# A change to a kernel

A Trainium2 kernel in Tile. Each change is traced through the code before it is run; then its result is given, and at the end why.

## The inputs

From the reference program:

~~~python
D_MODEL = 1024
BATCH = 1
SEQ = 512
DEPTH = 2
N_MIXERS = 2
N_POOL_LAYERS = (DEPTH + 1) // 2
N_ATTN_LAYERS = DEPTH // 2
ALPHA = (2.0 * DEPTH) ** 0.25
BETA = (8.0 * DEPTH) ** -0.25
LN_EPS = 1e-5
POOL_WINDOWS = (2, 4, 8, 16)
N_GROUPS = len(POOL_WINDOWS)
GROUP_W = D_MODEL // N_GROUPS
HEAD_DIM = 64
N_HEADS = D_MODEL // (2 * HEAD_DIM)
V_DIM = 2 * HEAD_DIM
D_ATTN = N_HEADS * V_DIM
Q_BLOCK = 128
NUM_BUCKETS = 32
MAX_EXACT = NUM_BUCKETS // 2
MAX_DISTANCE = 128
D_FF = ((int(math.ceil(8 * D_MODEL / 3)) + 255) // 256) * 256
kernel_name = "hybrid_pool_diffattn_deepnorm"
_drawn_inputs = setup_inputs
def setup_inputs(seed: int = 0) -> dict:
    key = jax.random.key(seed)
    ks = jax.random.split(key, 20)
    f32 = jnp.float32
    nrm = lambda k, s: jax.random.normal(k, s, f32)
    x = nrm(ks[0], (BATCH, SEQ, D_MODEL))
    pool_w = nrm(ks[1], (N_POOL_LAYERS, N_GROUPS, GROUP_W, GROUP_W)) * (GROUP_W ** -0.5) * BETA
    pool_scale = 1.0 + 0.02 * nrm(ks[2], (N_POOL_LAYERS, D_MODEL))
    w_qk = nrm(ks[3], (N_ATTN_LAYERS, D_MODEL, 2 * D_ATTN)) * (D_MODEL ** -0.5)
    w_v = nrm(ks[4], (N_ATTN_LAYERS, D_MODEL, D_ATTN)) * (D_MODEL ** -0.5) * BETA
    w_qkv = jnp.concatenate([w_qk, w_v], axis=-1)
    w_o = nrm(ks[5], (N_ATTN_LAYERS, D_ATTN, D_MODEL)) * (D_ATTN ** -0.5) * BETA
    lam_p = 0.1 * nrm(ks[6], (N_ATTN_LAYERS, 4, HEAD_DIM))
    subln_g = 1.0 + 0.02 * nrm(ks[7], (N_ATTN_LAYERS, V_DIM))
    rel_table = 0.5 * nrm(ks[8], (NUM_BUCKETS, N_HEADS))
    w_gate = nrm(ks[9], (DEPTH, D_MODEL, D_FF)) * (D_MODEL ** -0.5) * BETA
    w_up = nrm(ks[10], (DEPTH, D_MODEL, D_FF)) * (D_MODEL ** -0.5) * BETA
    w_down = nrm(ks[11], (DEPTH, D_FF, D_MODEL)) * (D_FF ** -0.5) * BETA
    ln_mix_g = 1.0 + 0.02 * nrm(ks[12], (DEPTH, D_MODEL))
    ln_mix_b = 0.02 * nrm(ks[13], (DEPTH, D_MODEL))
    ln_ffn_g = 1.0 + 0.02 * nrm(ks[14], (DEPTH, D_MODEL))
    ln_ffn_b = 0.02 * nrm(ks[15], (DEPTH, D_MODEL))
    return {"x": x, "pool_w": pool_w, "pool_scale": pool_scale, "w_qkv": w_qkv, "w_o": w_o,
            "lam_p": lam_p, "subln_g": subln_g, "rel_table": rel_table, "w_gate": w_gate,
            "w_up": w_up, "w_down": w_down, "ln_mix_g": ln_mix_g, "ln_mix_b": ln_mix_b,
            "ln_ffn_g": ln_ffn_g, "ln_ffn_b": ln_ffn_b}
def setup_inputs(seed=0):
    import zlib
    import numpy as np
    out = dict(_drawn_inputs(seed))
    spreads = {}
    factors = {'pool_scale': 8.0, 'subln_g': 8.0}
    for name, (base, spread) in spreads.items():
        noise = np.random.default_rng([zlib.crc32(name.encode()), seed]).standard_normal(out[name].shape)
        drawn = base * np.exp(spread * noise) if base else spread * noise
        out[name] = __import__('jax').numpy.asarray(drawn.astype(out[name].dtype))
    for name, factor in factors.items():
        out[name] = (out[name] * factor).astype(out[name].dtype)
    return out
~~~

## The kernel

This version passes the check below. Parts that the changes do not touch are left out, as marked.

~~~python
import math
from contextlib import ExitStack
import ml_dtypes
import numpy as np
import concourse.bass as bass
import concourse.tile as tile
from concourse import mybir
from concourse._compat import with_exitstack
from concourse.masks import make_identity
F32 = mybir.dt.float32
F32R = mybir.dt.float32r
BF16 = mybir.dt.bfloat16
AF = mybir.ActivationFunctionType
ALU = mybir.AluOpType
P = 128
S = 512
D = 1024
FF = 2816
DEPTH = 2
KB = D // P
SB = S // P
FB = FF // P
HEADS = 8
HD = 64
WINDOWS = (2, 4, 8, 16)
GW = D // 4
ALPHA = (2.0 * DEPTH) ** 0.25
EPS = 1e-5
LAMBDA_INIT = 0.8 - 0.6 * math.exp(-0.3 * 1)
NUM_BUCKETS = 32
MAX_EXACT = 16
MAX_DISTANCE = 128
MASKED = -1.0e30
LINE = 640
OFF = [0, 128, 384, 768]
AOFF = [896, 256, 640, 0]
AW = 1408
NSC = 1280
WBUFS = 6
RAWS = 5
HALF = FB // 2
DOWN = ("P1", "Q5", "P6", "Q3", "P7", "P2", "Q4")
SPLIT = (3, 4, 5, 6, 7, 8, 9, 10)
GATE = ("P1", "Q5", "P6", "Q3", "P7", "P2", "Q4")
PAIRS = [(0, 2), (2, 2), (4, 2), (6, 2), (8, 2), (10, 1)]
@with_exitstack
def trunk(ctx, tc, x, wall, pscale, lam_p, subln, table, lng, lnb, band, first, onehot, out):
    nc = tc.nc
    keep = ctx.enter_context(tc.tile_pool(name="keep", bufs=1))
    ps = ctx.enter_context(tc.tile_pool(name="ps", bufs=8, space=bass.MemoryType.PSUM))
    dram = ctx.enter_context(tc.tile_pool(name="dram", bufs=1, space=bass.MemoryType.DRAM))
    def bank(name):
        return ps.tile([P, 512], F32, tag="bank", name=name)
    xt = keep.tile([P, 2, 2, KB, 256], F32R, name="xt")
    def region(name):
        return keep.tile([P, 8192], F32R, tag="region", name=name)
    pooled = region("pooled").rearrange("p (i k t) -> p i k t", i=2, k=KB)
    ph, pl = pooled[:, 0], pooled[:, 1]
    def weight_pair(name):
        return tuple(
            keep.tile([P, 1024], F32R, tag=f"w{q}", name=f"{name}{q}", bufs=WBUFS) for q in "hl"
        )
    first_pair = weight_pair("pw0")
    res = keep.tile([P, SB, D], F32, name="res")
    def load_x(s):
        for d in range(2):
            c = slice(d * 512, (d + 1) * 512)
            nc.sync.dma_start(out=res[:, s, c], in_=x[s * P : (s + 1) * P, c])
    parts = {}
    raws = {}
    fetched = [0]
    divided = [0]
    total = wall.shape[0]
    def fetch(upto):
        while fetched[0] < min(upto, total):
            c = fetched[0]
            raws[c] = keep.tile([P, 1024], F32, tag="raw", name=f"raw{c}", bufs=RAWS)
            nc.sync.dma_start(out=raws[c], in_=wall[c])
            fetched[0] += 1
    def split(dst_h, dst_l, src, scale=1.0, low=None):
        if scale != 1.0:
            nc.scalar.mul(dst_h, src, scale)
            nc.vector.scalar_tensor_tensor(
                dst_l, src, scale, dst_h.bitcast(F32), op0=ALU.mult, op1=ALU.subtract
            )
        else:
            nc.scalar.copy(dst_h, src)
            (low or nc.vector).tensor_tensor(dst_l, src, dst_h.bitcast(F32), op=ALU.subtract)
    def ready(upto, low=None):
        while divided[0] < min(upto, total):
            c = divided[0]
            fetch(c + RAWS)
            h, l = weight_pair(f"w{c}")
            split(h, l, raws.pop(c), low=low)
            parts[c] = (h, l)
            divided[0] += 1
    def weights(c):
        ready(c + 1)
        return parts[c]
    def mm3(acc, a, b, start, stop):
        (ah, al), (bh, bl) = a, b
        nc.tensor.matmul(acc, ah, bh, start=start, stop=False)
        nc.tensor.matmul(acc, ah, bl, start=False, stop=False)
        nc.tensor.matmul(acc, al, bh, start=False, stop=stop)
    ident = keep.tile([P, P], F32, name="ident")
    mhalf = keep.tile([P, 1], F32, name="mhalf")
    eps_t = keep.tile([P, 1], F32, name="eps_t")
    gT = keep.tile([P, 2 * DEPTH, KB], F32, name="gT")
    bT = keep.tile([P, 2 * DEPTH, KB], F32, name="bT")
    def x_at(k, lo, hi):
        if hi - lo > 256:
            return tuple(xt[:, :, i, k, :] for i in range(2))
        a = lo // 256
        return tuple(xt[:, a, i, k, lo - 256 * a : hi - 256 * a] for i in range(2))
    def wide(acc, lo, hi):
        return acc.rearrange("p (a b) -> p a b", a=2) if hi - lo > 256 else acc[:, lo:hi]
    gbs = {}
    def load_gb(n):
        gb = keep.tile([P, 2, D], F32, tag="gb", name=f"gb{n}")
        nc.sync.dma_start(out=gb[:, 0, :], in_=lng[n : n + 1, :].broadcast_to([P, D]))
        nc.sync.dma_start(out=gb[:, 1, :], in_=lnb[n : n + 1, :].broadcast_to([P, D]))
        gbs[n] = gb
    def residual(s, d, acc, scale=ALPHA):
        z = res[:, s, d * 512 : (d + 1) * 512]
        nc.vector.scalar_tensor_tensor(z, z, scale, acc, op0=ALU.mult, op1=ALU.add)
    stats = {}
    def stat(n, s, d):
        if (n, s) not in stats:
            stats[n, s] = keep.tile([P, 2, 6], F32, tag="st", name=f"st{n}_{s}", bufs=4)
        nc.vector.bn_stats(stats[n, s][:, d, :], res[:, s, d * 512 : (d + 1) * 512])
    scales = {}
    def spread_of(n, s):
        mv = keep.tile([P, 2], F32, tag="mv", name=f"mv{n}_{s}", bufs=2)
        nc.vector.bn_aggr(mv, stats.pop((n, s)))
        rs = keep.tile([P, 1], F32, tag="rs", name=f"rs{n}_{s}", bufs=2)
        nc.gpsimd.tensor_scalar(rs, mv[:, 1:2], scalar1=EPS, scalar2=None, op0=ALU.add)
        nc.gpsimd.tensor_tensor(rs, rs, mhalf, op=ALU.pow)
        scales[n, s] = (mv, rs)
    def norm(n, s, done=None):
        if (n, s) not in scales:
            spread_of(n, s)
        mv, rs = scales.pop((n, s))
        z = res[:, s, :]
        if not done:
            nc.vector.tensor_scalar(
                z, z, scalar1=mv[:, 0:1], scalar2=rs, op0=ALU.subtract, op1=ALU.mult
            )
            return
        gb = gbs[n]
        halves = [slice(d * 512, (d + 1) * 512) for d in range(2)]
        for c in halves:
            nc.vector.scalar_tensor_tensor(
                z[:, c], z[:, c], mv[:, 0:1], gb[:, 0, c], op0=ALU.subtract, op1=ALU.mult
            )
        for c in halves:
# ... lines 156 to 158 left out
            done(s, c)
    def affine(n, s):
        z = res[:, s, :]
        gb = gbs[n]
        nc.vector.tensor_tensor(z, z, gb[:, 0, :], op=ALU.mult)
        nc.vector.tensor_tensor(z, z, gb[:, 1, :], op=ALU.add)
    turns = {}
    def transposed(n, s):
        turns[n, s] = [bank(f"pt{n}_{s}_{i}") for i in range(2)]
        for kk in range(KB):
            nc.tensor.transpose(
                turns[n, s][kk // 4][:, kk % 4 * P : (kk % 4 + 1) * P],
                res[:, s, kk * P : (kk + 1) * P],
                ident,
            )
    def turned(n, s):
        for i, pt in enumerate(turns.pop((n, s))):
            y = keep.tile([P, 4, P], F32, tag="y", name=f"y{n}_{s}_{i}", bufs=2)
# ... lines 177 to 187 left out
    def turn(n, s):
        transposed(n, s)
        turned(n, s)
    lines = dram.tile([HEADS, LINE], F32, name="lines")
    ctx.enter_context(tc.manual_schedule())
    with tc.tile_pool(name="pool", bufs=1) as pp:
        scrow = pp.tile([1, D], F32, name="scrow")
        nc.scalar.dma_start(out=scrow, in_=pscale)
        fh = pp.tile([P, 4, 256], F32R, name="fh")
        bh = pp.tile([P, 4, 512], F32R, name="bh")
# ... lines 198 to 203 left out
        d0 = pp.tile([16, 4, 16], F32, name="d0")
# ... lines 205 to 211 left out
        tb = pp.tile([33, HEADS], F32, name="tb")
        nc.gpsimd.memset(tb, MASKED)
        nc.sync.dma_start(out=tb[:32, :], in_=table)
        oh_ = pp.tile([33, LINE], F32, name="oh_")
# ... lines 216 to 218 left out
        fl = pp.tile([P, 4, 256], F32R, name="fl")
        still = pp.tile([P, P], F32, name="still")
# ... lines 221 to 224 left out
        xnh, xnl = (
            xt[:, i].rearrange("p a k s -> p (a k s)").rearrange("p (s d) -> p s d", s=SB)
            for i in range(2)
        )
        def split_x(s, d, low=None):
            c = slice(d * 512, (d + 1) * 512)
            split(xnh[:, s, c], xnl[:, s, c], res[:, s, c], low=low)
        one = pp.tile([1, P], F32R, name="one")
        nc.vector.memset(one.bitcast(F32), 1.0)
        sch = pp.tile([1, D], F32R, name="sch")
        scl = pp.tile([1, D], F32R, name="scl")
# ... lines 236 to 246 left out
        def scale_weights(c):
            raw = raws[c]
            for j in range(2):
                r = raw[:, j * 512 : (j + 1) * 512].rearrange("p (k e) -> p k e", k=2)
                nc.vector.tensor_tensor(
                    r,
                    r,
                    scb[c][:, j * GW : (j + 1) * GW].unsqueeze(1).to_broadcast([P, 2, GW]),
                    op=ALU.mult,
                )
        def pool_weights(c):
            h, l = weight_pair(f"pw{c}") if c else first_pair
            split(h, l, raws.pop(c))
            pw.append((h, l))
            divided[0] += 1
        mm = nc.tensor.matmul
        def xk(t, s, k):
            return t[:, s, k * P : (k + 1) * P]
        made = {(0, g): bank(f"pool0_{g}") for g in range(4)}
        def spread():
            for c in range(2):
                scb.append(bank(f"sc{c}"))
                cc = slice(c * 512, (c + 1) * 512)
                mm(scb[c], one, sch[:, cc], start=True, stop=False)
                mm(scb[c], one, scl[:, cc], start=False, stop=True)
        def low(t, ks):
            for k in ks:
                g = k // 2
                o = made[0, g][:, (k % 2) * 256 : (k % 2 + 1) * 256]
                if t == 0:
                    mm(o, xk(xnh, 0, k), fh[:, g, :], start=k % 2 == 0, stop=False)
                    mm(o, xk(xnh, 0, k), fl[:, g, :], start=False, stop=False)
                    mm(o, xk(xnl, 0, k), fh[:, g, :], start=False, stop=False)
                else:
                    mm(o, xk(xnh, 1, k), bh[:, g, 0:256], start=False, stop=False)
                    mm(o, xk(xnl, 1, k), bh[:, g, 0:256], start=False, stop=k % 2 == 1)
        def high(blocks, ks):
            for s in blocks:
                c = (3 - s) * P
                for k in ks:
                    g = k // 2
                    o = made[1, g][:, (k % 2) * 256 : (k % 2 + 1) * 256]
                    b = bh[:, g, c : c + 256]
                    mm(o, xk(xnh, s, k), b, start=s == 1 and k % 2 == 0, stop=False)
                    mm(o, xk(xnl, s, k), b, start=False, stop=s == 3 and k % 2 == 1)
        def split_pooled(half, *groups):
            for g in groups:
                c = slice(half * 256, (half + 1) * 256)
                split(
                    ph[:, 2 * g : 2 * g + 2, c],
                    pl[:, 2 * g : 2 * g + 2, c],
                    made[half, g].rearrange("p (k t) -> p k t", k=2),
                )
        mixes = {}
        def mixed(s, *ds):
            if s not in mixes:
                mixes[s] = [bank(f"mix{s}_{d}") for d in range(2)]
            acc = mixes[s]
# ... lines 305 to 317 left out
        def summed(s, *ds):
            for d in ds:
                residual(s, d, mixes[s][d])
                stat(0, s, d)
# ... lines 322 to 351 left out
        tbh = pp.tile([33, HEADS], F32R, name="tbh")
        tbl = pp.tile([33, HEADS], F32R, name="tbl")
        ohr = pp.tile([33, LINE], F32R, name="ohr")
        split(tbh, tbl, tb)
        ready(4, nc.gpsimd)
        def lines_sum():
            b = [bank(f"line{i}") for i in range(2)]
            for i in range(2):
                cc = slice(i * 512, min(LINE, (i + 1) * 512))
                bb = b[i][:HEADS, : cc.stop - cc.start]
                mm(bb, tbh, ohr[:, cc], start=True, stop=False)
                mm(bb, tbl, ohr[:, cc], start=False, stop=True)
            return b
# ... lines 365 to 383 left out
        line = pp.tile([HEADS, LINE], F32, name="line")
        far = pp.tile([HEADS, 1], F32, name="far")
# ... lines 386 to 392 left out
    ROWS = [slice(k, k + n) for k, n in PAIRS]
    def ffn(layer, late):
        n = 2 * layer + 1
        final = n == 2 * DEPTH - 1
        c0 = base[0]
        c1 = c0 + 2 * FB
        tt = nc.vector.tensor_tensor
        with tc.tile_pool(name=f"ffn{layer}", bufs=1) as fp:
            hid = fp.tile([P, FB, S], F32, name=f"hid{layer}")
            xs = region(f"xs{layer}").rearrange("p (m i k t) -> p m i k t", m=4, i=2, k=4)
            order = [k + j * HALF for k in range(HALF) for j in range(2)]
            tsum = dram.tile([4, len(PAIRS), P, 1024], F32, name=f"tsum{layer}")
            ssum = dram.tile([P, 2, 2, HALF, 256], F32, name=f"ssum{layer}")
            def block(i, b):
                if PAIRS[i][1] == 2:
                    return wall[c1 + 4 * i + b]
                return wall[c1 + 20 + b // 2][:, (b % 2) * 512 : (b % 2 + 1) * 512]
            items = [(p, i) for p in DOWN for i in range(len(PAIRS))]
            made, drops, prepared = {}, {}, [0, 0]
            fetched_items = [0]
            held = [fetched[0] - divided[0]]
            def fetch_item(j):
                p, i = items[j]
                w = 512 * PAIRS[i][1]
                t = keep.tile([P, 1024], F32, tag="raw", name=f"r{layer}_{j}", bufs=RAWS)[:, :w]
                src = {"P1": 0, "P2": 2, "Q3": 3}
                if p in src:
                    nc.sync.dma_start(out=t, in_=block(i, src[p]))
                else:
                    m = {"Q5": 0, "P6": 3, "P7": 1, "Q4": 2}[p]
                    nc.sync.dma_start(out=t, in_=tsum[m, i, :, :w])
                drops[j] = t
            def refill():
                while held[0] < RAWS:
                    if fetched[0] < c1:
                        fetch(fetched[0] + 1)
                    elif fetched_items[0] < len(items):
                        fetch_item(fetched_items[0])
                        fetched_items[0] += 1
                    else:
                        return
                    held[0] += 1
            chunks, index, steps = [], {}, []
            def step(kind, j):
                if kind == "cast" and steps and steps[-1][0] == "low":
                    steps.insert(len(steps) - 1, (kind, j))
                else:
                    steps.append((kind, j))
            for k in range(HALF):
                j0 = index[k] = len(chunks)
                c = c0 + 4 * k
                if k in SPLIT:
                    chunks += [(c, ()), (c, (c, c + 1)), (c, (c, c + 2)), (c + 2, ())]
                    chunks += [(c + 1, (c + 1, c + 2)), (c + 3, ()), (c, (c, c + 3))]
                    step("cast", j0)
                    for w in (
                        "low 0, sum 1, cast 1, sum 4, cast 3, cast 4, low 1, sum 2, cast 2, low 3, "
                        "low 2, sum 6, cast 5, cast 6, low 4, low 5, low 6"
                    ).split(", "):
                        steps.append((w[:-2], j0 + int(w[-1])))
                else:
                    for i in range(4):
                        chunks.append((c + i, ()))
                        step("cast", j0 + i)
                        step("low", j0 + i)
            uses = {}
            for kind, j in steps:
                c, pair = chunks[j]
                for d in pair if kind == "sum" else (c,):
                    uses[d] = (kind, j)
            halves = {j: parts[c0 + j] for j in range(divided[0] - c0)}
            finished = set(halves)
            while steps and steps[0][1] in finished:
                steps.pop(0)
            steps = [w for w in steps if w[1] not in finished]
            def advance(upto, strict=False):
                upto = min(upto, len(chunks))
                while not all(j in finished for j in range(upto)):
                    kind, j = steps.pop(1 if strict and steps[0][1] >= upto else 0)
                    c, pair = chunks[j]
                    refill()
                    t = raws[c]
                    if kind == "sum":
                        tt(t, raws[pair[0]], raws[pair[1]], op=ALU.add)
                    elif kind == "cast":
                        halves[j] = weight_pair(f"g{layer}_{j}")
                        nc.scalar.copy(halves[j][0], t)
                    else:
                        h, l = halves[j]
                        tt(l, t, h.bitcast(F32), op=ALU.subtract)
                        finished.add(j)
                    for d in set((c,) + pair):
                        if uses[d] == (kind, j):
                            raws.pop(d)
                            held[0] -= 1
            def ahead(upto):
                advance(upto)
                if upto > len(chunks):
                    prepare(upto - len(chunks), upto - len(chunks))
            def product(acc, j, lo, hi):
                h, l = halves[j]
                for k in range(KB):
                    mm3(
                        wide(acc, lo, hi),
                        (h[:, k * P : (k + 1) * P], l[:, k * P : (k + 1) * P]),
                        x_at(k, lo, hi),
                        k == 0,
                        k == KB - 1,
                    )
            def gated(f, pg, pu):
                sg = keep.tile([P, S], F32, tag="y", name=f"sg{layer}_{f}", bufs=2)
                nc.scalar.activation(sg, pg, AF.Silu)
                tt(hid[:, f, :], sg, pu, op=ALU.mult)
            def quarter(a, i, b):
                return xt[:, a, i, 4 * b : 4 * b + 4, :]
            def spare(row):
                return hid[:, row : row + 2, :].rearrange("p r (a t) -> p (r a) t", a=2)
            def sums_of_x():
                r0, r1, r2, r3 = spare(4), spare(15), spare(6), spare(17)
                def whole(t, a, b):
                    tt(t, quarter(a, 0, b).bitcast(F32), quarter(a, 1, b).bitcast(F32), op=ALU.add)
                def high(m, t):
                    nc.scalar.copy(xs[:, m, 0], t)
                def low(m, t):
                    tt(xs[:, m, 1], t, xs[:, m, 0].bitcast(F32), op=ALU.subtract)
                whole(r2, 0, 0)
                yield
                whole(r3, 0, 1)
                yield
                whole(r0, 1, 0)
                whole(r1, 1, 1)
                yield
                tt(r1, r0, r1, op=ALU.subtract)
                high(0, r1)
                tt(r0, r2, r0, op=ALU.subtract)
                high(2, r0)
                yield
                tt(r2, r1, r2, op=ALU.subtract)
                high(1, r2)
                low(0, r1)
                yield
                tt(r3, r3, r2, op=ALU.add)
                high(3, r3)
                low(2, r0)
                yield
                low(1, r2)
                yield
                low(3, r3)
                yield
            terms = {}
            rows_of = hid.rearrange("p (j k) t -> p j k t", j=2)
            def term_slice(k):
                return slice(k % 2 * 512, (k % 2 + 1) * 512)
            def load_terms(k):
                if k < HALF - 1:
                    c = c1 + 4 * (k // 2)
                    src = wall[c : c + 4][:, :, term_slice(k)].rearrange("(j r) p t -> p j r t", j=2)
                else:
                    src = wall[c1 + 20 : c1 + 22].rearrange("j p (r t) -> p j r t", r=2)
                if k == 1:
                    t = rows_of[:, :, 4:6, :]
                elif k % 2 == 0 and k < HALF - 1:
                    t = rows_of[:, :, 9:11, :]
                else:
                    t = keep.tile([P, 2, 2, 512], F32, tag="gb", name=f"b{layer}_{k}")
                for j in range(2):
                    nc.gpsimd.dma_start(out=t[:, j], in_=src[:, j])
                nc.gpsimd.dma_start(out=t[:, 0], in_=src[:, :, 1], accum_op=ALU.add)
                terms[k] = t
            def sum_terms(k):
                t = terms.pop(k)
                tt(t[:, 1, 1], t[:, 0, 0], t[:, 1, 1], op=ALU.add)
                tt(t[:, 1, 0], t[:, 1, 1], t[:, 1, 0], op=ALU.add)
                yield
                dst = tsum[:, k // 2, :, term_slice(k)].rearrange("(j r) p t -> p j r t", j=2)
                for j in range(2):
                    nc.scalar.dma_start(out=dst[:, j], in_=t[:, j])
                if k + 2 < HALF - 1 and k != 1:
                    load_terms(k + 2)
                if k == HALF - 2:
                    load_terms(HALF - 1)
            summed_rows = [0]
            behind = []
            def weight_sums():
                g = sum_terms(summed_rows[0])
                summed_rows[0] += 1
                next(g)
                behind.append(g)
            def sum_hidden(k):
                first, second = hid[:, k, :256], hid[:, k, 256:]
                a12, a22 = hid[:, k + HALF, :256], hid[:, k + HALF, 256:]
                u = fp.tile([P, 2, 256], F32, tag="u", name=f"u{layer}_{k}", bufs=1)
                v = fp.tile([P, 2, 2, 256], F32R, tag="v", name=f"v{layer}_{k}", bufs=2)
                tt(u[:, 0, :], first, second, op=ALU.subtract)
                tt(second, second, a22, op=ALU.subtract)
                tt(u[:, 1, :], a12, first, op=ALU.subtract)
                tt(u[:, 1, :], u[:, 1, :], second, op=ALU.add)
                yield
                nc.scalar.copy(v[:, :, 0, :], u)
                yield
                tt(v[:, :, 1, :], u, v[:, :, 0, :].bitcast(F32), op=ALU.subtract)
                yield
                nc.scalar.dma_start(out=ssum[:, :, :, k, :], in_=v.bitcast(F32))
            def catch_up():
                for g in list(behind):
                    if next(g, g) is g:
                        behind.remove(g)
            def split_item(j):
                w = 512 * PAIRS[items[j][1]][1]
                h, l = (t[:, :w] for t in weight_pair(f"d{layer}_{j}"))
                split(h, l, drops.pop(j))
                made[j] = (h, l)
            def left(j):
                p, i = items[j]
                r, m = ROWS[i], PAIRS[i][1]
                o = 2 * (j % 2)
                t = xs[:, j // 2 % 4, :, o : o + m, :]
                if p in ("P7", "Q3"):
                    nc.gpsimd.dma_start(out=t.bitcast(F32), in_=ssum[:, 0 if p == "P7" else 1, :, r, :])
                else:
                    q = slice(r.start + HALF, r.stop + HALF)
                    src = {
                        "P1": hid[:, r, :256], "Q5": hid[:, r, 256:], "P6": hid[:, r, :256],
                        "P2": hid[:, q, :256], "Q4": hid[:, q, 256:],
                    }[p]
                    if p == "P6":
                        tt(src, hid[:, r, 256:], src, op=ALU.subtract)
                    split(t[:, 0], t[:, 1], src)
                made[j] += (t[:, 0], t[:, 1])
            def prepare(upto, lefts):
                while prepared[0] < min(upto, len(items)):
                    refill()
                    split_item(prepared[0])
                    held[0] -= 1
                    prepared[0] += 1
                while prepared[1] < min(lefts, len(items)):
                    left(prepared[1])
                    prepared[1] += 1
            early = 3 if layer == 0 else 2
            accs = [(bank(f"g{layer}_{f}"), bank(f"u{layer}_{f}")) for f in range(early)]
            load_terms(0)
            load_terms(1)
            sums = sums_of_x()
            for lo in (0, 256):
                for f in range(early):
                    for i in range(2):
                        product(accs[f][i], 2 * f + i, lo, lo + 256)
                        if not lo and (f, i) in late:
                            late[f, i]()
                        if not lo:
                            advance(2 * early, True)
                        if final and not lo and f == 1:
                            affine(n - 1, i)
                    if lo:
                        advance(2 * f + 6)
                        gated(order[f], *accs[f])
                        catch_up()
                        if f < 2:
                            weight_sums()
                            next(sums)
                        if f == 1:
                            behind.append(sum_hidden(0))
            def plain(f):
                k = f // 2
                j = index[k] + 2 * (f % 2)
                a = (bank(f"g{layer}_{f}"), bank(f"u{layer}_{f}"))
                for i in range(2):
                    product(a[i], j + i, 0, S)
                    ahead(j + i + 5)
                    if f >= 3:
                        next(sums, None)
                    catch_up()
                gated(order[f], *a)
                if final and f < SB:
                    affine(n - 1, f)
                if f in (3, 5, 7):
                    weight_sums()
                if f == 3:
                    load_terms(3)
                if f % 2:
                    behind.append(sum_hidden(k))
            def strassen(k):
                names = {"P1": "A", "P6": "A", "P7": "A", "Q4": "A", "Q5": "C", "Q3": "C", "P2": "B"}
                banks = {b: bank(f"{b}{layer}_{k}") for b in "ACB"}
                lefts = {
                    "P1": [quarter(0, i, 0) for i in range(2)],
                    "P2": [quarter(0, i, 1) for i in range(2)],
                    "Q4": [quarter(1, i, 1) for i in range(2)],
                }
                for m, p in enumerate(("Q5", "P6", "P7", "Q3")):
                    lefts[p] = [xs[:, m, i] for i in range(2)]
                rows = hid[:, k : k + HALF + 1 : HALF, :]
                first, second = rows[:, :, :256], rows[:, :, 256:]
                def both(t):
                    return t.rearrange("p (f t) -> p f t", f=2)
                def tile_of(i):
                    return keep.tile([P, S], F32, tag="y", name=f"sg{layer}_{k}_{i}", bufs=2)
                for j, p in enumerate(GATE):
                    acc = banks[names[p]]
                    h, l = halves[index[k] + j]
                    xh, xl = lefts[p]
                    for f in range(2):
                        o = acc[:, f * 256 : (f + 1) * 256]
                        for kk in range(4):
                            c = slice((4 * f + kk) * P, (4 * f + kk + 1) * P)
                            for e, (w, x) in enumerate(((h, xh), (h, xl), (l, xh))):
                                nc.tensor.matmul(
                                    o, w[:, c], x[:, kk, :],
                                    start=p in ("P1", "Q5", "P2") and f + kk + e == 0,
                                    stop=p in ("Q4", "Q3", "P2") and (f, kk, e) == (1, 3, 2),
                                    skip_group_check=True,
                                )
                    acc = both(acc)
                    if p == "P1":
                        g0 = tile_of(0)
                        nc.scalar.copy(both(g0), acc)
                    elif p == "Q5":
                        nc.scalar.copy(second, acc)
                    elif p == "P6":
                        nc.scalar.copy(first, acc)
                    elif p == "Q3":
                        tt(first, acc, first, op=ALU.subtract)
                    elif p == "P7":
                        tt(second, second, acc, op=ALU.subtract)
                    elif p == "P2":
                        tt(both(g0), acc, both(g0), op=ALU.add)
                    else:
                        g1 = tile_of(1)
                        nc.scalar.activation(both(g1), acc, AF.Silu)
                    ahead(index[k] + j + 6)
                    catch_up()
                    if p == "P2":
                        nc.scalar.activation(g0, g0, AF.Silu)
                    elif p == "Q4":
                        tt(first, both(g0), first, op=ALU.mult)
                        tt(second, both(g1), second, op=ALU.mult)
                if k < HALF - 1:
                    weight_sums()
                behind.append(sum_hidden(k))
            f = early
            while f < FB:
                if f // 2 in SPLIT:
                    strassen(f // 2)
                    f += 2
                else:
                    plain(f)
                    f += 1
            load_gb(n if final else n - 1)
            while behind:
                catch_up()
            fetched[0] = divided[0] = c1 + FB
            def store(s, c):
                nc.sync.dma_start(out=out[s * P : (s + 1) * P, c], in_=res[:, s, c])
            def add_to(s, d, acc, scale=1.0, op=ALU.add):
                z = res[:, s, d * 512 : (d + 1) * 512]
                nc.vector.scalar_tensor_tensor(z, z, scale, acc, op0=ALU.mult, op1=op)
            def multiply(j, accs, which):
                p, i = items[j]
                wh, wl, h, l = made[j]
                first = p in ("P1", "Q5", "P2") and i == 0
                last = i == len(PAIRS) - 1
                m = PAIRS[i][1]
                for s in which:
                    for k in range(m):
                        r = slice(s * P, (s + 1) * P)
                        c = slice(k * 512, (k + 1) * 512)
                        for e, (x, y) in enumerate(((h, wh), (h, wl), (l, wh))):
                            nc.tensor.matmul(
                                accs[s], x[:, k, r], y[:, c],
                                start=first and k == 0 and e == 0,
                                stop=last and k == m - 1 and e == 2,
                                skip_group_check=True,
                            )
            tail = 5 if final else 3
            banks = {}
            done = store if final else None
            for p in DOWN:
                j0 = DOWN.index(p) * len(PAIRS)
                if p in ("P1", "Q5", "P2"):
                    banks[p] = [bank(f"{p}_{layer}_{s}") for s in range(2)]
                accs = banks[{"P1": "P1", "Q5": "Q5", "Q3": "Q5", "P2": "P2"}.get(p, "P1")]
                together = len(PAIRS) - (tail if p == "Q4" else 0)
                for i in range(together):
                    j = j0 + i
                    prepare(j + 5, j + 4)
                    if p == "Q4":
                        if i == together - 1:
                            prepare(len(items), len(items))
                            if not final:
                                ready(c1 + FB + 2)
                        for s in range(2):
                            if final or i == s:
                                spread_of(n, s)
                            if final or i == s + 1:
                                norm(n, s, done)
                    multiply(j, accs, range(2))
                    if not final and p in ("P1", "Q5") and i in (1, 3):
                        affine(n - 1, 2 * (p == "Q5") + i // 2)
                for s in range(2):
                    if p == "P1":
                        add_to(s, 0, accs[s], ALPHA)
                    elif p == "Q5":
                        add_to(2 + s, 1, accs[s], ALPHA)
                    elif p == "P6":
                        add_to(s, 1, accs[s], ALPHA, op=ALU.subtract)
                    elif p == "Q3":
                        add_to(s, 1, accs[s])
                        stat(n, s, 1)
                    elif p == "P7":
                        add_to(2 + s, 1, accs[s], op=ALU.subtract)
                        stat(n, 2 + s, 1)
                    elif p == "P2":
                        add_to(s, 0, accs[s])
                        stat(n, s, 0)
                    elif p == "Q4":
                        if s == 0 and not final:
                            turn(n, 0)
                        for i in range(len(PAIRS) - tail, len(PAIRS)):
# ... lines 811 to 813 left out
                        norm(n, 2 + s, done)
                        if not final:
                            turn(n, 1 + s)
                            ready(c1 + FB + 3 + s)
            base[0] = c1 + FB
    def attention(late):
        n = 2
        with tc.tile_pool(name="attn", bufs=1) as ap:
            lp = ap.tile([P, 4, HD], F32, tag="bias", name="lp", bufs=2)
# ... lines 823 to 826 left out
            gcol = ap.tile([P, 1], F32, name="gcol")
            nc.sync.dma_start(out=gcol, in_=subln.rearrange("o p -> p o"))
            ones = ap.tile([P, P], F32R, name="ones")
            nc.gpsimd.memset(ones.bitcast(F32), 1.0)
            nlam = ap.tile([P, 1], F32, name="nlam")
            ah = ap.tile([P, AW], F32R, name="ah")
            al = ap.tile([P, AW], F32R, name="al")
            for t in (ah, al):
                nc.gpsimd.memset(t[:, :P].bitcast(F32), 0.0)
            def scalars():
                lj = ap.tile([P, HD], F32, name="lj")
                le = ap.tile([P, 2], F32, name="le")
# ... lines 839 to 849 left out
                nc.vector.tensor_scalar(
                    gcol, gcol, scalar1=1.0 - LAMBDA_INIT, scalar2=None, op0=ALU.mult
                )
            whole = region("heads").rearrange("p (h i t) -> p h i t", h=HEADS, i=2)
# ... lines 854 to 857 left out
            def take(count):
                c = where[0]
                where[0] += count
                return [weights(c + i) for i in range(count)]
            vs, vw, qk, soft, outs, mid, biases = {}, {}, {}, {}, {}, {}, {}
            started = {}
            def start_values(h, j):
                c, i = h // 2, h % 2
                if c not in vw:
                    vw[c] = take(2)
                if j == 0:
# ... lines 869 to 880 left out
            def values(h):
                for j in range(2):
                    if j or h not in started:
                        start_values(h, j)
                vh = ap.tile([P, 2, 256], F32R, tag="vh", name=f"vh{h}", bufs=3)
                vl = ap.tile([P, 2, 256], F32R, tag="vl", name=f"vl{h}", bufs=3)
                return vh, vl, started.pop(h)
            def split_values(h, v):
                vh, vl, acc = v
                split(vh.rearrange("p a b -> p (a b)"), vl.rearrange("p a b -> p (a b)"), acc)
                vs[h] = (vh, vl)
            def query(acc, w, lo, hi):
                wh, wl = w
                for k in range(KB):
                    mm3(
                        wide(acc, lo, hi),
                        (wh[:, k * P : (k + 1) * P], wl[:, k * P : (k + 1) * P]),
                        x_at(k, lo, hi),
                        k == 0,
                        k == KB - 1,
                    )
            def split_query(h, nm, acc):
                hh, ll = (slots[6 if nm == "q" else 7][:, i, :] for i in range(2))
                split(hh, ll, acc, -(HD**-0.5) if nm == "q" else 1.0)
                qk[h, nm] = (hh, ll)
            def load_bias(h):
                t = ap.tile([P, S], F32, tag="bias", name=f"bias{h}", bufs=2)
                row = lines[h : h + 1, :]
                nc.sync.dma_start(
                    out=t,
                    in_=bass.AP(
                        tensor=row.tensor,
                        offset=row.offset + 1,
                        ap=[[1, P], [1, S]],
                    ),
                )
                biases[h] = t
            def start_scores(h):
                soft[h] = [ap.tile([P, NSC], F32, tag=f"p{c}", name=f"p{c}_{h}") for c in range(2)]
                mn = ap.tile([P, 4, 2], F32, tag="mn", name=f"mn{h}", bufs=2)
                sm = ap.tile([P, 4, 2], F32, tag="sm", name=f"sm{h}", bufs=2)
                w1 = ap.tile([P, 4], F32, tag="w1", name=f"w1_{h}", bufs=2)
                mid[h] = (mn, sm, w1)
# ... lines 924 to 947 left out
            def combine(h, q):
                _, sm, w1 = mid[h]
                p0, p1 = soft[h]
                r = slice(OFF[q], OFF[q] + (q + 1) * P)
                nc.vector.reciprocal(sm[:, q, :], sm[:, q, :])
                nc.vector.tensor_scalar(
                    p1[:, r], p1[:, r], scalar1=sm[:, q, 1:2], scalar2=nlam,
                    op0=ALU.mult, op1=ALU.mult,
                )
                nc.vector.scalar_tensor_tensor(
                    p0[:, r], p0[:, r], sm[:, q, 0:1], p1[:, r], op0=ALU.mult, op1=ALU.add
                )
            def transposed(h):
                a = soft.pop(h)[0]
                for nb, ks in enumerate(((0,), (3, 1), (2,))):
                    pt = bank(f"at{h}_{nb}")
                    o = 0
                    for k in ks:
                        for q in range(k, SB):
                            nc.tensor.transpose(
                                pt[:, o : o + P],
# ... lines 969 to 974 left out
            def mix(h):
                vo = (h % 2) * P
                acc = bank(f"o{h}")
                for k in range(SB):
                    vh, vl = vs[2 * (h // 2) + k // 2]
                    w0 = max((SB - k) * P, 256)
                    mm3(
                        acc[:, S - w0 :],
                        (vh[:, k % 2, vo : vo + P], vl[:, k % 2, vo : vo + P]),
                        (ah[:, AOFF[k] : AOFF[k] + w0], al[:, AOFF[k] : AOFF[k] + w0]),
                        k == 0,
                        k == SB - 1,
                    )
                sq = ap.tile([P, S], F32, tag="sq", name=f"sq{h}")
                sh = ap.tile([P, S], F32R, tag="sqh", name=f"sqh{h}")
                sl = ap.tile([P, S], F32R, tag="sql", name=f"sql{h}")
                nc.scalar.activation(sq, acc, AF.Square)
                split(sh, sl, sq, low=nc.gpsimd if h < HEADS - 1 else None)
                outs[h] = (acc, sh, sl)
            def root(h):
                acc, sh, sl = outs[h]
                ss = bank(f"ss{h}")
                nc.tensor.matmul(ss, ones, sh, start=True, stop=False)
                nc.tensor.matmul(ss, ones, sl, start=False, stop=True)
                rs = ap.tile([P, S], F32, tag="rso", name=f"rso{h}")
                nc.scalar.activation(rs, ss, AF.Ln, bias=eps_t, scale=1.0 / (2 * HD))
                nc.scalar.activation(rs, rs, AF.Exp, scale=-0.5)
                outs[h] = (acc, rs)
            def scaled(h):
                acc, rs = outs[h]
                nc.vector.scalar_tensor_tensor(rs, acc, gcol, rs, op0=ALU.mult, op1=ALU.mult)
                oh, ol = (slots[h if h < 6 else 16 + h][:, i, :] for i in range(2))
                split(oh, ol, rs)
                outs[h] = (oh, ol)
            def gather(part, s, ws, between=lambda: None):
                acc = [bank(f"wo{part}_{s}_{d}") for d in range(2)]
                for js in ((0,), (1,), (2,), (3,)) if (part, s) == (0, 3) else (range(3), (3,)):
                    if js[-1] == (2 if (part, s) == (0, 3) else 3):
                        between()
                    for d in range(2):
                        for j in js:
                            mm3(
                                acc[d],
                                tuple(t[:, s * P : (s + 1) * P] for t in outs[4 * part + j]),
                                tuple(t[:, d * 512 : (d + 1) * 512] for t in ws[j]),
                                j == 0,
                                j == 3,
# ... lines 1022 to 1025 left out
            for h in range(HEADS):
# ... lines 1027 to 1033 left out
                if h == 0:
                    scalars()
                if 0 < h <= SB:
                    affine(n - 1, h - 1)
                if h == SB + 1:
                    load_gb(n)
                if h > 1:
# ... lines 1041 to 1081 left out
            ]
            for s in range(SB):
                acc = gather(0, s, ws, between[s])
                ready(cw + min(5 + s, WBUFS) if s < 3 else cw + 8)
# ... lines 1086 to 1089 left out
            ws = take(4)
            for s in range(SB):
                acc = gather(1, s, ws)
                if s == 0:
# ... lines 1094 to 1103 left out
    def later(n, s):
        return lambda: turn(n, s)
# ... lines 1106 to 1108 left out
def buckets(rel):
    nn = np.maximum(rel, 0)
    nf = np.maximum(nn, 1).astype(np.float32)
    large = MAX_EXACT + (
        np.log(nf / np.float32(MAX_EXACT)) / np.float32(math.log(MAX_DISTANCE / MAX_EXACT))
        * np.float32(NUM_BUCKETS - MAX_EXACT)
    ).astype(np.int32)
    return np.where(nn < MAX_EXACT, nn, np.minimum(large, NUM_BUCKETS - 1))
def constants():
    i = np.arange(P)[:, None]
    t = np.arange(256)[None, :]
    band = np.zeros((P, 4, 256), np.float32)
    first = np.zeros((16, 4, 16), np.float32)
# ... lines 1122 to 1132 left out
def layout(w):
    def cols(m, width):
        k, n = m.shape
        return m.reshape(k // P, P, n // width, width).transpose(2, 1, 0, 3)
# ... lines 1137 to 1139 left out
    def ffn(layer):
        g = cols(w["w_gate"][layer], P)
        u = cols(w["w_up"][layer], P)
        for k in range(HALF):
            f = [k, k + HALF]
            if k in SPLIT:
                halves = [m[f][:, :, h : h + 4] for m, h in ((g, 0), (u, 0), (u, 4), (g, 4))]
                pieces.append(np.stack(halves).transpose(0, 2, 1, 3, 4).reshape(4, P, 1024))
            else:
                pieces.append(np.stack([g[f], u[f]], 1).reshape(4, P, 1024))
        d = w["w_down"][layer].reshape(2, HALF, P, 2, 512)
        for k, n in PAIRS:
            q = d[:, k : k + n].transpose(0, 3, 2, 1, 4)
# ... lines 1153 to 1169 left out
def kernel(**inputs):
# ... lines 1171 to 1194 left out
    args = [
        nc.dram_tensor(n, a.shape, mybir.dt.from_np(a.dtype), kind="ExternalInput").ap()
        for n, a in arrays.items()
    ]
    args.append(nc.dram_tensor("out", (S, D), F32, kind="ExternalOutput").ap())
# ... lines 1200 to 1204 left out
~~~

## The check

Each version is built for the chip and then run in the instruction-level simulator with its race detector on. The run must end, and the outputs must be finite and agree with the reference within bounds. A version can fail by a data race, a semaphore race, a deadlock, NaN or inf, wrong values, a read of memory that it has not written, or a refusal by the build. The simulator fills memory that was never written with NaN and refuses most reads of bytes that still belong to an earlier tile. Tile gives a tile its slot at its first write; tiles of one tag take their slots in the order in which the code first writes them, while other ready work may be reordered; a deadlock over slots is found when the kernel is built.

## Change 1, to the kernel above

~~~diff
--- before.py
+++ after.py
@@ -40,7 +40,7 @@
 RAWS = 5
 HALF = FB // 2
 DOWN = ("P1", "Q5", "P6", "Q3", "P7", "P2", "Q4")
-SPLIT = (3, 4, 5, 6, 7, 8, 9, 10)
+SPLIT = tuple(range(3, 11))
 GATE = ("P1", "Q5", "P6", "Q3", "P7", "P2", "Q4")
 PAIRS = [(0, 2), (2, 2), (4, 2), (6, 2), (8, 2), (10, 1)]
 @with_exitstack
@@ -516,7 +516,6 @@
                 def low(m, t):
                     tt(xs[:, m, 1], t, xs[:, m, 0].bitcast(F32), op=ALU.subtract)
                 whole(r2, 0, 0)
-                yield
                 whole(r3, 0, 1)
                 yield
                 whole(r0, 1, 0)
@@ -549,9 +548,7 @@
                     src = wall[c : c + 4][:, :, term_slice(k)].rearrange("(j r) p t -> p j r t", j=2)
                 else:
                     src = wall[c1 + 20 : c1 + 22].rearrange("j p (r t) -> p j r t", r=2)
-                if k == 1:
-                    t = rows_of[:, :, 4:6, :]
-                elif k % 2 == 0 and k < HALF - 1:
+                if k % 2 == 0 and k < HALF - 1:
                     t = rows_of[:, :, 9:11, :]
                 else:
                     t = keep.tile([P, 2, 2, 512], F32, tag="gb", name=f"b{layer}_{k}")
@@ -567,7 +564,7 @@
                 dst = tsum[:, k // 2, :, term_slice(k)].rearrange("(j r) p t -> p j r t", j=2)
                 for j in range(2):
                     nc.scalar.dma_start(out=dst[:, j], in_=t[:, j])
-                if k + 2 < HALF - 1 and k != 1:
+                if k + 2 < HALF - 1:
                     load_terms(k + 2)
                 if k == HALF - 2:
                     load_terms(HALF - 1)
@@ -641,15 +638,17 @@
                             late[f, i]()
                         if not lo:
                             advance(2 * early, True)
-                        if final and not lo and f == 1:
-                            affine(n - 1, i)
+                            if (f, i) != (0, 1):
+                                next(sums, None)
+                            if final and f == 1:
+                                affine(n - 1, i)
                     if lo:
                         advance(2 * f + 6)
                         gated(order[f], *accs[f])
                         catch_up()
+                        next(sums, None)
                         if f < 2:
                             weight_sums()
-                            next(sums)
                         if f == 1:
                             behind.append(sum_hidden(0))
             def plain(f):
@@ -659,16 +658,13 @@
                 for i in range(2):
                     product(a[i], j + i, 0, S)
                     ahead(j + i + 5)
-                    if f >= 3:
-                        next(sums, None)
+                    next(sums, None)
                     catch_up()
                 gated(order[f], *a)
                 if final and f < SB:
                     affine(n - 1, f)
                 if f in (3, 5, 7):
                     weight_sums()
-                if f == 3:
-                    load_terms(3)
                 if f % 2:
                     behind.append(sum_hidden(k))
             def strassen(k):
~~~

### Trace

1. The hunks in order.
   - `SPLIT` becomes `tuple(range(3, 11))`.
   - `sums_of_x` loses its first `yield`, so `r2` and `r3` (hid rows 6,7 and 17,18) are filled in one step.
   - `load_terms(1)` leaves `rows_of[:, :, 4:6, :]` and takes a new tile of tag `gb` in pool `keep`.
   - `sum_terms(1)` now calls `load_terms(3)` itself.
   - The early loop calls `next(sums, None)` at `lo == 0` except at (0, 1), and at `lo == 256` for every f. The final `affine` keeps its condition.
   - `plain` calls `next(sums, None)` for every f and loses `load_terms(3)` at f == 3.

2. `SPLIT`: `range(3, 11)` gives 3, 4, 5, 6, 7, 8, 9, 10, the same eight values. Membership tests `k in SPLIT` in the kernel and in `layout` are unchanged. No effect.

3. Do the sums now overwrite hid rows that others hold? `spare(4)` is rows 4,5; `spare(15)` is 15,16; `spare(6)` is 6,7; `spare(17)` is 17,18. `load_terms(0)` takes `rows_of[:, :, 9:11, :]`, which is rows 9,10 and 20,21. The old `load_terms(1)` took rows 4,5 and 15,16, exactly `r0` and `r1`, and the change moves it away. `gated` in the early loop writes `order[0..2]` = 0, 11, 1. `order` reaches row 4 only at f = 8, inside `strassen(4)`. No clash of rows remains.

4. Does the generator finish before its results are read? After the removed yield it has seven yields: (r2, r3), (r0, r1), (high 0, high 2), (high 1, low 0), (r3, high 3, low 2), (low 1), (low 3). In the final layer early = 2, and `lo == 0` advances it at (0,0), (1,0), (1,1), so three steps; `lo == 256` adds two; `plain(2)` adds two. All seven are issued before `strassen(3)` at f = 6 reads `xs`. In layer 0 early = 3 gives five steps at `lo == 0`, then two more. `next(sums, None)` tolerates exhaustion. In time.

5. Are the xt quarters written when read? Step 1 reads `quarter(0, ...)`, the same half that `product(..., 0, 256)` reads just before it. Step 2 at (1, 0) reads `quarter(1, ...)`, written at least in part by the `turn` calls passed in `late`. The keys of `late` are in left-out lines. Calls at (0, 0), (0, 1) or (1, 0) would come before the read in code order, since `late[f, i]()` stands above `next`. The printed lines show nothing against it, and nothing more can be settled here.

6. `xs` operands: `high` is a ScalarE copy from fp32 SBUF to the F32R region and `low` is a VectorE subtract in SBUF; both are unchanged forms, only issued earlier. Tag `region` gets its `xs` slot at `high(0, r1)`. The earlier holder is `pooled` or `heads`. Attention's printed readers of `heads` (`gather` through `outs`) are issued before `ffn(1, ...)` unless a hidden `late` entry holds one. Nothing printed blocks it.

7. Tag `gb`: `keep` has `bufs=1` and neither `load_gb` nor `load_terms` passes `bufs`, so there is one slot. Size is 2·1024·4 = 8192 bytes per partition for `gb{n}`, and 2·2·512·4 = 8192 for `b{layer}_{k}`. No space grows.

8. Layer 0 through that slot. n = 1, `final` is false, so no `affine` runs in the gate phase; `affine(0, ...)` runs in the down phase after `load_gb(0)`, which stands after the `while f < FB` loop. The printed lines show no earlier `gb` tile needed during this gate phase. The chain is b0_1, b0_3, b0_5, b0_7, b0_9, b0_10, gb0. `sum_terms(1)` yields after its VectorE adds; on resumption it issues the ScalarE stores to `tsum`, then `load_terms(3)`, whose write waits for those stores. `weight_sums` for k = 3 comes at f = 5, after that resumption. Layer 0 closes.

9. Final layer: who owns the slot on entry? In `attention`, n = 2 and `if h == SB + 1: load_gb(n)` puts `gb2` there. Its readers are `affine(n - 1, ...)` of `ffn(1)`, where n = 3: `tt(z, z, gb[:, 0, :])` and `tt(z, z, gb[:, 1, :])`. They run for s = 0, 1 at (f = 1, `lo == 0`) and for s = 2, 3 in `plain(2)` and `plain(3)` by `if final and f < SB`. Thus `gb2` is live until the end of `plain(3)`.

10. In the earlier code the first `gb` tile of this layer was b1_3, written by `load_terms(3)` at f == 3, after `affine(n - 1, f)` with f = 3. That is the ordering the change removes. Now `load_terms(1)` stands before the early loop, and its GpSimd DMA is the first write of b1_1. It must wait until `gb2` is released, so for all four `affine` calls.

11. Is anything waiting on b1_1 ahead of those calls? At `lo == 256`, f = 0 `weight_sums` runs `sum_terms(0)`, which reads rows 9,10,20,21 and is fine. At f = 1 it runs `sum_terms(1)`: `tt(t[:, 1, 1], t[:, 0, 0], t[:, 1, 1], op=ALU.add)` on VectorE, reading b1_1. `affine(2, 2)` and `affine(2, 3)` are also VectorE and come later in the code.

12. The loop: VectorE stands at the b1_1 add, which waits for the GpSimd load; the load waits for `gb2` to be released; the release waits for `affine(2, 2)` and `affine(2, 3)`, which stand behind the add on the same queue. The Trainium skill's PSUM page calls the VectorE queue strict FIFO, so an add that waits holds everything behind it.

13. Can reordering break the loop? `affine(2, 2)` has no data dependence on b1_1, so a scheduler free to hoist it past `sum_terms(1)` would escape. The whole of this code runs under `ctx.enter_context(tc.manual_schedule())`, which by its name keeps the order as written. How far ready work still moves under it is not shown; this is the main doubt.

14. Later tiles: b1_3 follows b1_1 through `catch_up`, then b1_5 to b1_10 and `load_gb(3)`, with no `affine(2, ...)` after f = 3. No further cycle appears there.

15. Ranking: the sums' rows and counts close; the `late` keys are unseen but consistent. The cycle over the single `gb` slot in the final layer is met first and does not depend on timing if the written order holds. The forecast is a deadlock found when the kernel is built.

Verdict before the run: it deadlocks (chance of passing: 10 in 100).

### Result

The version deadlocked.

~~~text
DeadlockException: Deadlock detected!
Tile b1_1_6448 (needed by I-6449, InstDMACopy from kernel.py::556) is waiting for a slot of tag 'gb' of pool 'keep' (bufs=1); all of that tag's slots are held by gb2_5338.
Tile raw113_6797 (needed by I-6798, InstDMACopy from kernel.py::78) is waiting for a slot of tag 'raw' of pool 'keep' (bufs=5); all of that tag's slots are held by raw108_6632, raw109_6641, raw110_6703, raw111_6709, raw112_6754.
If the tiles on a line above must be live at the same time, raise bufs= for their tag or give some of them another tag.
  line 1196, in kernel: with tile.TileContext(nc) as tc:
~~~

## Trying a fix

Steps 9 to 12 found this fault: `b1_1` waits for the only `gb` slot, held by `gb2`, whose last two `affine` readers stand behind the VectorE add that reads `b1_1`. The wait of `raw113` for `raw108` to `raw112` likely follows from the same stalled VectorE queue.

~~~diff
--- before.py
+++ after.py
@@ -629,5 +629,6 @@
             accs = [(bank(f"g{layer}_{f}"), bank(f"u{layer}_{f}")) for f in range(early)]
             load_terms(0)
-            load_terms(1)
+            if not final:
+                load_terms(1)
             sums = sums_of_x()
             for lo in (0, 256):
@@ -646,4 +647,8 @@
                         advance(2 * f + 6)
                         gated(order[f], *accs[f])
+                        if final and f == 0:
+                            affine(n - 1, 2)
+                            affine(n - 1, 3)
+                            load_terms(1)
                         catch_up()
                         next(sums, None)
@@ -662,6 +667,4 @@
                     catch_up()
                 gated(order[f], *a)
-                if final and f < SB:
-                    affine(n - 1, f)
                 if f in (3, 5, 7):
                     weight_sums()
~~~

All four readers of `gb2` now precede the first write of `b1_1`, and the add in `sum_terms(1)` comes later still, so the wait cycle is gone with one slot. The second half of `xt` must be turned before the `lo == 256` products, so normalized blocks 2 and 3 are ready for their earlier affines. The remaining risk is the unseen `late` keys: the sum at (1, 0) might read a quarter before its turn. The early `xs` writes are a smaller risk. Chance of passing: 82 in 100.

The patched version passed the check.

The pass shows that the slot cycle is gone. It does not test each moved line alone, and the patched version was not run on a chip. The patch cures the fault and keeps the earlier sums. It gives up the early start of `load_terms(1)` in the final layer. The forecast's worry about `late` caused no failure. The link from the stalled VectorE queue to the `raw` tiles stays likely: no run tested it alone.

## Why change 1 failed

A tag with one slot serves a new tile only after the last reader of the old one, and an in-order queue must not put that reader behind an instruction that needs the new tile. The slot rule comes from `bufs=1` and the build's message, the queue rule from step 12. Before the change, `load_terms(1)` used hid rows, and the layer's first `gb` tile came at f == 3, after the last `affine(n - 1, f)`.

On a chip. The build stops while the instructions are being ordered, so no program exists and nothing reaches a chip.

The trace in hindsight. The forecast was right, and steps 9 to 12 decided it. Step 13's doubt, whether a scheduler might hoist `affine(2, 2)` past the add, is settled for this code: the build reported the deadlock.

The counts of step 4 and the sizes of step 7 hold on a recount. Step 5 rested on the left-out keys of `late`, and step 6 on left-out readers of `heads`. The patched version keeps the calls of `next(sums, None)` where the change put them, and the check found no fault there.

To carry over. When a change moves a buffer into a pool tag with one slot, find the tile that holds the slot at that point and check that no remaining use of it stands behind, in its engine's queue, or depends on, an instruction that waits for the new tile.
